# A change to a kernel

A Trainium2 kernel in raw Bass. Each change is traced through the code before it is run; then its result is given, and at the end why.

## The inputs

From the reference program:

~~~python
D_MODEL = 1024
BATCH = 1
SEQ = 256
DEPTH = 2
N_MIXERS = 2
SSM_EXPAND = 2
SSM_D_INNER = SSM_EXPAND * D_MODEL
SSM_HEADDIM = 64
SSM_N_HEADS = SSM_D_INNER // SSM_HEADDIM
SSM_N_GROUPS = 8
SSM_HEADS_PER_GROUP = SSM_N_HEADS // SSM_N_GROUPS
SSM_D_STATE = 128
SSM_CONV_K = 4
SSM_CHUNK = 128
SSM_CONV_DIM = SSM_D_INNER + 2 * SSM_N_GROUPS * SSM_D_STATE
SSM_IN_DIM = SSM_D_INNER + SSM_CONV_DIM + SSM_N_HEADS
ATTN_HEAD_DIM = 64
ATTN_N_HEADS = D_MODEL // (2 * ATTN_HEAD_DIM)
ATTN_V_DIM = 2 * ATTN_HEAD_DIM
ATTN_QKV_DIM = 3 * D_MODEL
ROT_DIM = ATTN_HEAD_DIM // 4
ROPE_THETA = 500000.0
Q_BLOCK = 128
MOE_GROUPS = 4
MOE_EXPERTS_PER_GROUP = 8
MOE_N_EXPERTS = MOE_GROUPS * MOE_EXPERTS_PER_GROUP
MOE_TOP_K = 2
MOE_D_FF = 512
MOE_BLOCK = 128
DEEPNORM_ALPHA = (2 * DEPTH) ** 0.25
DEEPNORM_BETA = (8 * DEPTH) ** -0.25
NORM_EPS = 1e-5
N_SSM_LAYERS = (DEPTH + N_MIXERS - 1) // N_MIXERS
N_ATTN_LAYERS = DEPTH // N_MIXERS
N_META = 16
EXPAND = 2
BLOCK = 128
def setup_inputs(seed=0):
    out = dict(first_inputs(seed))
    for name, value in second_inputs(seed + 1).items():
        if name != "x":
            out[name + "_2"] = value
    return out
def setup_inputs(seed=0):
    import zlib
    import numpy as np
    out = dict(_drawn_inputs(seed))
    spreads = {}
    factors = {'ssm_d': 5.437,
     'ssm_norm_w': 3.256,
     'attn_lam_k2': 3.53,
     'attn_subln_w': 5.825,
     'norm_g_2': 6.636,
     'mla_g_q_lat_2': 8.0,
     'mla_g_kv_lat_2': 8.0,
     'mla_g_qn_2': 8.0,
     'mla_g_kn_2': 8.0,
     'swa_g_qn_2': 8.0,
     'swa_g_kn_2': 8.0,
     'swa_sink_2': 8.0,
     'lru_b_a_2': 64.0,
     'lru_b_x_2': 63.924,
     'lru_conv_b_2': 8.0}
    for name, (base, spread) in spreads.items():
        noise = np.random.default_rng([zlib.crc32(name.encode()), seed]).standard_normal(out[name].shape)
        drawn = base * np.exp(spread * noise) if base else spread * noise
        out[name] = jnp.asarray(drawn.astype(out[name].dtype))
    for name, factor in factors.items():
        out[name] = (out[name] * factor).astype(out[name].dtype)
    return out
~~~

## The kernel

This version passes the check below. Parts that the changes do not touch are left out, as marked.

~~~python
import itertools
import math
from contextlib import ExitStack
import numpy as np
import concourse.bass as bass
from concourse import mybir
ALU = mybir.AluOpType
ACT = mybir.ActivationFunctionType
AXX = mybir.AxisListType.X
F32 = mybir.dt.float32
F32R = mybir.dt.float32r
BF16 = mybir.dt.bfloat16
# ... lines 13 to 20 left out
NE = 32
# ... lines 22 to 43 left out
    def __init__(self, sem, keys, after=None):
        self.sem, self.keys, self.raised, self.after = sem, list(keys), 0, after
# ... lines 46 to 69 left out
        before, self.gone[id(b)], self.at[key] = self.gone.get(id(b)), gone, b
# ... lines 71 to 87 left out
def bc(ap, axis, n):
# ... lines 89 to 91 left out
    return a.broadcast_to(s)
def area(t, at, shape):
    n = int(np.prod(shape))
    ap = t[:, at:at + n]
    if len(shape) == 2:
        ap = ap.rearrange("p (a b) -> p a b", a=shape[0])
    elif len(shape) == 3:
        ap = ap.rearrange("p (a b c) -> p a b c", a=shape[0], b=shape[1])
    elif len(shape) == 4:
        ap = ap.rearrange("p (a b c d) -> p a b c d", a=shape[0], b=shape[1], c=shape[2])
    return ap
class Arena:
    def __init__(self, t, size, at=0):
        self.t, self.size, self.at = t, size, at
    def __call__(self, *shape):
        n = int(np.prod(shape))
        assert self.at + n <= self.size, (self.at, n, self.size)
        a = area(self.t, self.at, shape)
        self.at += n
        return a
def build(nc, A, out):
    ctx = ExitStack()
    with ctx:
# ... lines 115 to 144 left out
        lnb = sb("lnb", [128, 2, 1024])
        with nc.sbuf_tensor("hr", [128, 2, 2, 1024], F32R) as hr:
            pass
        big = sb("big", [128, 16 * 272])
# ... lines 149 to 151 left out
        work = sb("work", [128, 7680])
# ... lines 153 to 172 left out
        consts, late, ln_in, small_in, stored = sem("consts"), sem("late"), sem("ln_in"), sem("small_in"), sem("stored")
# ... lines 174 to 180 left out
        ln_out = Sig(sem("ln_out"), [k + (i,) for k in NORMS for i in range(2)])
# ... lines 182 to 202 left out
        L2, P16 = range(2), range(NE // 2)
        rank_mm, ranked = sig("rank_mm", L2, range(2)), sig("ranked", L2, range(2))
        cnt_mm, flagged = sig("cnt_mm", L2), sig("flagged", L2)
        listed, tabled = sig("listed", L2, (-1, 0, 1) + tuple(range(2, NE // 2, 2))), then(acum_mm, L2)
        high_in, low_in = sig("high_in", L2), sig("low_in", L2)
        slot_mm, swt_in = sig("slot_mm", L2, P16), sig("swt_in", L2, P16)
        yh = Sig(sem("yh"), [(l, p, n) for l, p, n in each(L2, P16, range(2)) if n or p < NE // 2 - 1])
        gat_mm, xg0, xg1 = sig("gat_mm", L2, P16, range(2)), sig("xg0", L2, P16), sig("xg1", L2, P16)
# ... lines 211 to 214 left out
        ys0, ys1, spr_mm = sig("ys0", L2, P16), sig("ys1", L2, P16[:-1]), sig("spr_mm", L2, P16[:-1])
        last_mm = Sig(sem("last_mm"), [(l, n, t) for l, t, n in each(L2, range(2), range(2))])
# ... lines 217 to 319 left out
        MOE_CHUNKS = [(name, p, a) for p in range(NE // 2 - 2) for name in ("mg", "mu", "md") for a in range(2)] + [
            (name, p, a) for names in (("mg", "mu"), ("md",)) for p in (NE // 2 - 2, NE // 2 - 1) for name in names
# ... lines 322 to 344 left out
        ring.add(("lat", 0), 1, lat_mm(1, 0), E)
        ring.add(("lat", 1), 1, lat_mm(1, 1), E)
        ring.add(("eg", 0), 1, eg_mm(3), E)
        ring.add(("uq", 0), 1, pq_mm(1, 1), E)
        ring.add(("ukv",), 1, pk_mm(3, 1), E)
        ring.add(("uq", 1), 1, pq_mm(3, 1), E)
        ring.add(("eg", 1), 1, eg_mm(7), E)
        ring.add(("eg", 2), 1, eg_mm(11), E)
        ring.add(("sq", 0), 1, pq_mm(5, 2), E)
        ring.add(("skv",), 1, pk_mm(4, 2), E)
        ring.add(("eg", 3), 1, eg_mm(15), E)
        ring.add(("sq", 1), 1, pq_mm(7, 2), E)
        ring.add(("eo", 0, 0), 1, eo_mm(0, 0, 2, 0), E)
        for n, k0 in ((0, 8), (1, 0), (1, 8)):
            ring.add(("eo", n, k0), 1, eo_mm(n, k0, 1 if n and k0 else 2, 0), E)
        for cb in range(8):
            if cb == 0 or cb == 4:
                if cb == 0:
                    ring.add(("ow", 0), 1, og_mm(0, 1), E)
                ring.add(("lru", cb // 4), 1, lr_mm(cb + 3, 7), E)
            if cb < 7:
                ring.add(("ow", cb + 1), 1, og_mm(cb + 1, 1), E)
        ring.add(("oo", 0, 0), 1, oo_mm(1, 1, 256), E)
        ring.add(("oo", 0, 1), 1, oo_mm(1, 1, 256), E)
        ring.last(ring.chunks["lru", 1][0])
        ring.add(("oo", 1, 1), 1, oo_mm(1, 1, 256), E)
        ring.add(("oo", 1, 0), 1, oo_mm(1, 1, 256), E)
        ygT = area(big, 0, (16, 256))
        m = Arena(small, 704)
        dt, dtA, acum, nega, expa, dte = m(2, 32), m(2, 32), m(2, 32), m(32), m(2, 32), m(32)
        t1, t2 = m(2, 32), m(2, 32)
        ssq, rsg = m(4), m(4)
        wzdt = area(big, 0, (8, 288))
        def wo(hf, n):
            return kview(8, 512)(ring.view("wo", hf, n))
        def wflat(hf, n):
            return ring.view("wo", hf, n)[:, 0:3584]
        wsumv = ring.view("sum")[:, 0:3584]
        def ya(t, hf):
            return ygT[:, hf:14:2, t * 128:(t + 1) * 128]
        m = Arena(work, 7680)
        acT = m(256)[0:32]
        zs, cv, cs = m(2, 2, 256), m(4, 256), m(2, 4, 256)
        xdt, xD, yv = m(2, 256), m(2, 256), m(2, 256)
        dec = m(2, 4, 128)
        segr = lnb
        ysum = area(work, 2304, (7, 128))
        xde, Bl, S0 = m(256), m(128), m(256)
        m = Arena(small, 704)
        st, mv, rs_ = m(2, 2, 6), m(2, 2), m(2)
        m(2)
        gl, el, mk, rk, pick, tmp = m(2, 8), m(2, 32), m(2, 32), m(2, 32), m(2, 2, 32), m(2, 32)
        wg, oh = pick[:, 0], pick[:, 1]
        mx, mi, s4, mxg, shift = m(2, 8), m(2, 8), m(2, 8), m(2, 8), m(40)
        wres, wtmp = m(2, 32), m(2, 32)
        slot, wsl = m(2, 4), m(2)
        wsum = wtmp.rearrange("p t e -> p (t e)")[:, 0:40]
        m = Arena(work, 7680)
        m(1792)
        token, scaled = m(128).bitcast(BF16), m(128)
        xgT, sg, hs, hT = m(2, 8, 256), m(512), m(512), m(4, 128)
        hT15 = hs.rearrange("p (f s) -> p f s", f=4)
        xR = xgT[:, 1]
        ys = area(big, 0, (1024,))
        mst = small[:, 696:700]
        aside = [big[:, 0:2048], big[:, 2048:4096]]
# ... lines 411 to 417 stand in the diff
        mxs, sums, ss = [m(2, 2), m(2, 2)], [m(2, 2), m(2, 2)], m(4, 2)
        u4 = [m(2, 64) for _ in range(4)]
        m = Arena(work, 7680)
        qs, ks_, vs_ = m(2, 512), m(2, 512), [m(2, 512), m(2, 512)]
        ae = [m(2, 384), m(2, 384)]
        aT, osb = [m(3, 128), m(3, 128)], m(4, 2, 128)
        oT = area(big, 0, (8, 256))
        qT = [area(big, 2048, (4, 256)), area(big, 3072, (4, 256))]
        kT = [area(ring_t[:, NSLOT - 1, :], i * 1024, (4, 256)) for i in range(2)]
        m = Arena(small, 704)
        m(32)
        zss, zrs = m(3, 2), m(4)
        s2 = [m(3, 2), m(3, 2)]
        mxn, sm, esk = [m(3), m(3)], [m(3), m(3)], m(3)
        spl, sp2, sp3 = m(32), m(32), m(32)
# ... lines 433 to 439 stand in the diff
        lat, junk = area(work, m.at, (3, 704)), area(work, m.at + 2112, (384,))
        sqb_q, uq = m(3, 2, 192), m(3, 2, 64)
        es, pt = [m(3, 272), m(3, 272)], [m(3, 272), m(3, 272)]
        RQ, RK = m(3, 2, 64), m(3, 2, 64)
        tail = ring_t[:, NSLOT - 2:NSLOT, :].rearrange("p s n -> p (s n)")
        m = Arena(tail, 8192)
        UQ, UK = m(3, 2, 192), m(3, 2, 192)
        vb = [m(3, 2, 128), m(3, 2, 128)]
        QN, KN = [m(2, 272), m(2, 272)], [m(2, 272), m(2, 272)]
        QR, KR = [m(272), m(272)], [m(272), m(272)]
        QM, KM, VM = m(3, 4, 16), m(3, 4, 16), m(2, 128)
        yT = area(big, 0, (16, 272))
        rt = lnb[:, :, :].rearrange("p a b -> p (a b)")
        squares = [sqb_q, area(rt, 576, (3, 2, 192))]
        cM, sM = area(rt, 0, (3, 32)), area(rt, 96, (3, 32))
        cS, sS = area(rt, 192, (3, 64)), area(rt, 384, (3, 64))
        m = Arena(work, 7680)
        xc, sgt = [m(2, 272), m(2, 272)], [m(2, 272), m(2, 272)]
        rr, tu, hf = [m(2, 2, 272), m(2, 2, 272)], m(2, 2, 272), m(2, 2, 272)
        m = Arena(tail, 8192)
        ii, aa, tt = ([m(2, 2, 272), m(2, 2, 272)] for _ in range(3))
        ysum2 = m(6, 128)
        wsum2 = [lnb[:, :, :].rearrange("p a n -> p (a n)"), area(work, 6528, (1024,))]
        def oo(hf, n):
            return kview(8, 512)(ring.view("oo", hf, n))
        def oflat(hf, n, c0=0, c1=3072):
            return ring.view("oo", hf, n)[:, c0:c1]
        def yo(t, hf):
            return yT[:, hf:12:2, 16 + t * 128:144 + t * 128]
        def flat(x):
            return x.rearrange("p a b c -> p (a b c)")
        gate_b, up_b, th_b, row_b = ps[0], ps[1], ps[1], ps[2:4]
        BEHIND = {2: 1, 4: 2}
        def gat_b(s):
            return (gate_b, up_b) if s in BEHIND else row_b
        macc = [[ps[4], ps[5]], [ps[6], ps[7]]]
        oacc = {"p1": ps[2], "p6": ps[2], "p7": ps[2], "p5": ps[3], "c12": ps[3], "p3": ps[3],
                "p2": ps[7], "c11": ps[7], "c22": ps[5], "c21": ps[7], "p4": ps[7]}
        ab, eb, ob = Banks(ps), Banks(ps), Banks(ps)
        def tensor_warm(e, bank, n):
            for i in range(n):
                e.matmul(bank[:, :], identb, negU.rearrange("p a b -> p (a b)"), start=True, stop=True)
        def tensor_turn(e, s, t, n, bank):
            for k in range(4):
                i = e.transpose(bank[:, k * 128:k * 128 + 128], h[:, t, (4 * n + k) * 128:(4 * n + k + 1) * 128], ident)
            i.then_inc(*turned.up(s, t, n))
        rank_b, count_b = [ps[5]], [ps[4]]
        def tensor_in(e, g, part):
            i = g % 2
            wv = kview(8, 512)(ring.view("w", g))
            wb = kview(8, 512)(ring.view("BC", g // 2))
            half, j = part // 2, part % 2
            if half < 2:
                w0 = kview(8, 128)(ring.view("w", 0)[:, 1024 * j:1024 * j + 1024])
                lw = (wv[:, :, 256 + 128 * j:384 + 128 * j] if g else w0) if half == 0 else \
                    wb[:, :, 256 * j + 128 * i:256 * j + 128 * i + 128]
                if g == 0:
                    for ks in (range(4), range(4, 8)):
                        if half == 0:
                            e.wait_ge(first_in[j], 16)
                            e.wait_ge(x_in[ks[0] // 4], 16)
                        elif j == 0:
                            e.wait_ge(*(ring("BC", 0) if ks[0] else (bc_in, 16)))
                        last = project(e, ps[2 + half][:, j * 256:(j + 1) * 256], lambda k: lw[:, k, :],
                                       lambda k: xS[:, k, :], ks, start=ks[0] == 0, stop=ks[0] == 4)
                else:
# ... lines 506 to 533 left out
        def tensor_scan(e, g, part):
# ... lines 535 to 551 left out
            elif part == 1:
                if g == 0:
# ... lines 554 to 556 left out
                    for t in range(2):
                        b = ps[4 + t]
                        e.matmul(b[:, :], identb, negU.rearrange("p a b -> p (a b)"), start=True, stop=True)
                        for hh in range(4):
                            last = e.matmul(b[:, hh * 128:(hh + 1) * 128],
                                            dtA[:, t, hh:hh + 1].broadcast_to([128, 128]),
# ... lines 563 to 666 left out
        def tensor_gather(e, l, s, parts=(0, 1)):
# ... lines 668 to 672 left out
            for i in parts:
                b = gat_b(s)[i]
                if s == 0:
                    e.wait_ge(*ln_out(f"m{l}", 1, i))
                    tensor_gather_tile(e, 1, i).then_inc(*gat_mm.up(l, 0, i))
# ... lines 678 to 695 left out
                last.then_inc(*gat_mm.up(l, s, i))
# ... lines 697 to 706 left out
        OLD_ROWS = {(NE // 2 - 2, "mu", 0): (0, 0), (NE // 2 - 2, "mu", 1): (0, 1),
                    (NE // 2 - 1, "mg", 0): (1, 0), (NE // 2 - 1, "mg", 1): (1, 1)}
# ... lines 709 to 761 left out
        def tensor_down(e, l, p, ns=(0, 1)):
            e.wait_ge(*hT_in(l, p))
            hx_ = hT15 if p == NE // 2 - 1 else hT
            for n in ns:
# ... lines 766 to 776 left out
                b, s = row_b[n], 1 if p < 2 else 3 if p == 2 else min(p + 2, NE // 2 - 1)
# ... lines 778 to 790 left out
        def tensor_spread(e, l, p, parts=SUMS):
            e.wait_ge(*swt_in(l, p))
            if p == NE // 2 - 1:
# ... lines 794 to 803 left out
            if parts[-1] == (1, 1):
                last.then_inc(*spr_mm.up(l, p))
        def tensor_moe(e, l):
            tensor_gather(e, l, 0)
            for p in P16:
# ... lines 809 to 823 left out
                elif p < NE // 2 - 2:
# ... lines 825 to 829 left out
                elif p == NE // 2 - 2:
# ... lines 831 to 843 left out
            tensor_spread(e, l, NE // 2 - 1)
# ... lines 845 to 862 left out
        def crowded(e, l, body, own, keys, go, v):
            paired, turns = body is sync_crowded, body is tensor_crowded or body is scalar_crowded
            with e.If(v):
# ... lines 866 to 870 left out
                with e.Fori(0, NE // 2 if paired else NE) as i:
# ... lines 872 to 888 left out
        def tensor_crowded(e, l, i, x):
# ... lines 890 to 892 left out
            for t in range(2):
# ... lines 894 to 897 left out
                for f in range(4):
                    last = e.transpose(ps[2][:, f * 128:(f + 1) * 128], hx[:, f * 128:(f + 1) * 128], ident)
                last.then_inc(*xp.up(t, "T"))
                e.wait_ge(*xd(t, "hT"))
                for n in range(2):
                    project(e, macc[t][n][:, :], lambda f: hTx[:, f, :], lambda f: wdv[:, 4 * n + f, :],
                            range(4), start=False, stop=False).then_inc(*xp.up(t, f"d{n}"))
        def scalar_crowded(e, l, i, x):
            xp, xd, xa = Sig(x_pe, X_PE), Sig(x_dve, X_DVE), Sig(x_act, X_ACT)
            for t in range(2):
# ... lines 908 to 910 left out
                e.activation(gx, ps[0][:, :], ACT.Silu).then_inc(*xa.up(t))
        def vector_crowded(e, l, i, x):
            xp, xd, xa = Sig(x_pe, X_PE), Sig(x_dve, X_DVE), Sig(x_act, X_ACT)
            for t in range(2):
                e.wait_ge(*xa(t))
                e.wait_ge(*xp(t, "u"))
                e.tensor_tensor(hx, gx, ps[1][:, :], ALU.mult).then_inc(*xd.up(t, "x"))
                e.wait_ge(*xd(t, "x"))
                e.tensor_scalar(hx, hx, wres[:, t, 0:1], None, ALU.mult).then_inc(*xd.up(t, "h"))
                e.wait_ge(*xp(t, "T"))
                e.tensor_copy(hTx, ps[2][:, :].rearrange("p (f s) -> p f s", f=4)).then_inc(*xd.up(t, "hT"))
# ... lines 922 to 1539 left out
                    last = e.matmul(eb["oo", own][:, 0:w], yT[:, k, 16 + t * 128:144 + t * 128], oo(k % 2, n)[:, k // 2, c:c + w],
                                    start=own == "g" and k == 12, stop=k == ks[-1], skip_group_check=True)
                if ks[-1] == 15:
                    last.then_inc(*oo_mm.up(n, t, c))
        def tensor_odd(e):
            e.wait_ge(*zT_in(1, 0, 1))
            tensor_odd_first(e, "oc", 0, 144)
            tensor_rms(e, 1, 1)
            tensor_odd_first(e, "og", 0, 144)
            eb.give(eb["eo", 1, 1], eo_in(1, 1))
            e.wait_ge(*zT_in(1, 1, 1))
            tensor_odd_first(e, "oc", 144, 272)
            tensor_odd_first(e, "og", 144, 272)
            for cb in range(8):
                tensor_odd_gates(e, cb)
                if cb < 7:
                    tensor_odd_conv(e, cb + 1)
                    tensor_odd_gate(e, cb + 1)
            for name in SEVEN:
                tensor_odd_mix(e, name)
            e.wait_ge(*y_in(6))
            tensor_odd_late(e, (12, 13))
            e.wait_ge(*y_in(7))
            tensor_odd_late(e, (14, 15))
        def tensor(e):
            e.wait_ge(*zeroed("ones"))
            for i in range(14):
                e.matmul(ps[6][:, 0:128], ones[:, :], ones[:, :], start=True, stop=True)
            for part in range(4):
                tensor_in(e, 0, part)
            tensor_first_gate(e)
            e.wait_ge(ident_in, 16)
            for g in range(8):
                for part in range(4):
                    tensor_scan(e, g, part)
                    if g == 7:
                        tensor_mix(e, ("p1", "p5", "p2", "p6")[part])
                    elif part < 3:
                        tensor_in(e, g + 1, 2 * part)
                        if g + part == 0:
                            tensor_decay(e)
                        tensor_in(e, g + 1, 2 * part + 1)
            for name, t, n in (("c11", 0, 0), ("c22", 1, 1), ("c12", 0, 1), ("c21", 1, 0)):
                tensor_last_group(e, name, t, n)
            for name in ("p3", "p7", "p4"):
                tensor_mix(e, name)
            tensor_router(e, 0, (ps[0], ps[2]), (ps[1], ps[4]), ps[6])
            tensor_ranks(e, 0, rank_b[0], count_b[0], ps[6], ps[1])
            tensor_moe(e, 0)
            tensor_attention(e)
            ab.skip(3)
            banks = []
            for what in ("lg0", "lg1", "turn0", "turn1"):
                b, gone = ab.take((what,), routed(1))
                if gone:
                    e.wait_ge(*gone)
                banks.append(b)
            tensor_router(e, 1, banks[0:2], banks[2:4], ab["acc", 0, 0])
            rank_b.append(ab["acc", 0, 1])
            count_b.append(banks[3])
            tensor_ranks(e, 1, rank_b[1], count_b[1], ab["acc", 0, 0])
            tensor_moe(e, 1)
            tensor_even(e)
            tensor_odd(e)
        def scalar_turned(e, s, t, n, bank):
            e.wait_ge(*turned(s, t, n))
# ... lines 1606 to 1612 stand in the diff
                e.wait_ge(*mm_off(g - 2))
            e.activation(cs[:, g % 2], cv, ACT.Silu).then_inc(*cs_in.up(g))
        def scalar_z(e, g):
            e.wait_ge(*mm_z(g))
            if g > 1:
                e.wait_ge(*gated(g - 2))
            e.activation(zs[:, g % 2].rearrange("p t n -> p (t n)"), ps[7][:, :], ACT.Silu).then_inc(*zs_in.up(g))
        def scalar_rows(e, g):
            e.dma_start(segr[:, g % 2, :], acum_rows[4 * g:4 * g + 4].rearrange("h l -> (h l)").unsqueeze(0)
                        .broadcast_to([128, 1024])).then_inc(rows_in[g % 2], 16)
        def scalar_mamba(e):
            e.wait_ge(consts, 48)
            e.activation(nega, R("a_log"), ACT.Exp).then_inc(*nega_e.up(0))
            scalar_cs(e, 0)
            e.wait_ge(*dt_abs(0))
            e.activation(t1, t1, ACT.Exp, scale=-1.0).then_inc(*as_.up())
            e.wait_ge(*as_())
            e.activation(t2, t1, ACT.Ln, bias=1.0).then_inc(*dt_ln.up(0))
            e.wait_ge(*mm_z(0))
            e.activation(zs[:, 0, 0], ps[7][:, 0:256], ACT.Silu).then_inc(*as_.up())
            e.activation(zs[:, 0, 1], ps[5][:, 0:256], ACT.Silu).then_inc(*zs_in.up(0))
            e.wait_ge(*acT_in(0))
            e.dma_start(acum_rows, acT).then_inc(rows_out, 16)
            e.wait_ge(*dte_d(0))
            e.activation(dte, dte, ACT.Exp).then_inc(*as_.up())
            e.activation(expa, acum, ACT.Exp).then_inc(*expa_e.up(0))
            for g in range(8):
                e.wait_ge(*mm_cb(g))
                if g:
                    e.wait_ge(*mm_S(g - 1))
                e.copy(Bl, ps[1][:, 0:128]).then_inc(*Bl_in.up(g))
                for t in range(2):
                    e.wait_ge(*dec_d(g, t))
                    e.activation(dec[:, t], dec[:, t], ACT.Exp).then_inc(*dec_e.up(g, t))
                if g == 0:
                    e.wait_ge(rows_out, 32)
                    scalar_rows(e, 1)
                    scalar_rows(e, 2)
                elif g < 6:
                    scalar_rows(e, g + 2)
                elif g == 7:
                    load_ln(e, 0)
                e.wait_ge(*mm_S(g))
                e.copy(S0, ps[6][:, 0:256]).then_inc(*S0_in.up(g))
                e.wait_ge(*gated(g))
                e.activation(xD[:, 0], yv[:, 0], ACT.Square, accum_out=ssq[:, 0:1]).then_inc(*as_.up())
                e.activation(xD[:, 1], yv[:, 1], ACT.Square, accum_out=ssq[:, 1:2]).then_inc(*y_sq.up(g))
                if g < 7:
                    scalar_cs(e, g + 1)
                    scalar_z(e, g + 1)
                e.wait_ge(*tr_y(g))
                e.activation(ygT[:, 2 * g, :], ps[4][:, 0:256], ACT.Copy, scale=C("norm_w", 2 * g)).then_inc(*as_.up())
                e.activation(ygT[:, 2 * g + 1, :], ps[4][:, 256:512], ACT.Copy,
                             scale=C("norm_w", 2 * g + 1)).then_inc(*ygT_in.up(g))
            e.wait_ge(late, 64)
            e.wait_ge(*mm_off(6))
            e.wait_ge(*cs_in(7))
            e.activation(cv[0:16].rearrange("p a b -> p (a b)"), hm[0:16], ACT.Square, scale=1.0 / 32,
                         accum_out=mst[0:16, 0:1]).then_inc(*z_sq.up(0, 2))
            e.wait_ge(*z_rs(0, 2))
            e.activation(hm[0:16], hm[0:16], ACT.Copy, scale=mst[0:16, 0:1]).then_inc(*mz_in.up(0))
        def scalar_mixed(e, l, turn):
            for t in range(2):
                for n in range(2):
                    scalar_turned(e, f"m{l}", t, n, turn[n])
            if l == 0:
# ... lines 1679 to 1691 left out
        def scalar_gathered(e, l, s):
            e.wait_ge(*gat_mm(l, s, 1))
            e.copy(gathered(s, 1), gat_b(s)[1][:, :].rearrange("p (k n) -> p k n", k=4 if s < 2 else 2)
                   ).then_inc(*xg1.up(l, s))
        def scalar_rows_high(e, l, p):
            e.wait_ge(*swt_in(l, p))
            if p:
                e.wait_ge(*spr_mm(l, p - 1))
# ... lines 1700 to 1703 left out
        def scalar_moe(e, l):
            scalar_gathered(e, l, 0)
            for p in P16:
# ... lines 1707 to 1711 left out
                if p == NE // 2 - 1:
# ... lines 1713 to 1718 left out
                if p == 0 or 2 < p < NE // 2 - 2:
                    scalar_gathered(e, l, p + 2 if p else 1)
                if p == NE // 2 - 1:
                    e.wait_ge(*swt_in(l, p))
                    e.wait_ge(*spr_mm(l, p - 1))
# ... lines 1724 to 1728 left out
                elif p < NE // 2 - 2:
# ... lines 1730 to 1819 left out
        def scalar_square(e, s, t, n):
            e.wait_ge(*(eo_in(n, t) if s else ln_out("f1", t, n)))
            e.activation(zt[t][:, n * 512:(n + 1) * 512] if s else zjunk[2 * t + n], hrows(t)[:, n * 512:(n + 1) * 512], ACT.Square, scale=1.0 / 32,
# ... lines 1823 to 2147 left out
                if g < 7:
                    vector_conv(e, g + 1, 0)
                if g == 0:
                    for t in range(2):
                        e.wait_ge(*mm_seg(t))
                        e.tensor_tensor(dec[:, t], ps[4 + t][:, :].rearrange("p (h l) -> p h l", h=4),
                                        bc(acum[:, t, hs_], 2, 128), ALU.subtract).then_inc(*dec_d.up(g, t))
                e.wait_ge(*mm_cb(g))
                e.wait_ge(*Bl_in(g))
                for t in range(2):
                    e.wait_ge(*dec_e(g, t))
                    e.tensor_tensor(dec[:, t], dec[:, t], bc(ps[1][:, 128 + 128 * t:256 + 128 * t], 1, 4),
                                    ALU.mult).then_inc(*(vs.up() if t == 0 else dec_in.up(g)))
                if g < 7:
                    vector_conv(e, g + 1, 1)
                else:
                    vector_mix(e)
                e.wait_ge(*mm_y(g))
                if g:
                    e.wait_ge(*tr_y(g - 1))
                e.wait_ge(*xd_in(g))
                e.tensor_tensor(yv, ps[0][:, :].rearrange("p (t n) -> p t n", t=2), xD, ALU.add).then_inc(*yv_in.up(g))
                e.wait_ge(*mm_off(g))
                e.tensor_tensor(xde.rearrange("p (h q) -> p h q", h=4),
                                ps[6][:, 0:256].rearrange("p (h q) -> p h q", h=4),
                                bc(expa[:, 1, hs_], 2, 64), ALU.mult).then_inc(*off_in.up(g))
                e.wait_ge(*off_in(g))
                e.wait_ge(*yv_in(g))
                e.tensor_tensor(yv[:, 1], yv[:, 1], xde, ALU.add).then_inc(*vs.up())
                e.wait_ge(*vs())
                e.wait_ge(*zs_in(g))
                e.tensor_tensor(yv, yv, zs[:, i], ALU.mult).then_inc(*gated.up(g))
                e.wait_ge(*y_sq(g))
                e.tensor_scalar(rsg[:, 0:2], ssq[:, 0:2], 1.0 / 256, EPS1, ALU.mult, ALU.add).then_inc(*y_var.up(g))
                e.wait_ge(*gated(g))
                e.wait_ge(*y_rs(g))
                e.tensor_scalar(yv[:, 0], yv[:, 0], rsg[:, 0:1], None, ALU.mult).then_inc(*vs.up())
                e.tensor_scalar(yv[:, 1], yv[:, 1], rsg[:, 1:2], None, ALU.mult).then_inc(*y_norm.up(g))
        def vector_residual(e, t, n, acc, done):
            hh = h[:, t, n * 512:(n + 1) * 512]
            e.wait_ge(*done(t, n))
            e.scalar_tensor_tensor(out=hh, in0=hh, scalar=ALPHA, in1=acc[n][:, :], op0=ALU.mult,
                                   op1=ALU.add).then_inc(*vs.up())
        def vector_stats(e, t, n):
            e.wait_ge(*vs())
            e.bn_stats(st[:, t, n, :], h[:, t, n * 512:(n + 1) * 512]).then_inc(*vs.up())
        def vector_stats_sum(e, t, n, done):
            e.wait_ge(*done(t, n))
            e.bn_stats(st[:, t, n, :], macc[t][n][:, :]).then_inc(*vs.up())
        def vector_ln_sum(e, s, t, done):
            for n in range(2):
                vector_stats_sum(e, t, n, done)
            vector_ln_var(e, s, t)
            vector_ln_rest(e, s, t)
        def vector_ln(e, s, t, acc, done):
            for n in range(2):
                vector_residual(e, t, n, acc, done)
                vector_stats(e, t, n)
            vector_ln_var(e, s, t)
            vector_ln_rest(e, s, t)
        def vector_ln_var(e, s, t):
            e.wait_ge(*vs())
            e.bn_aggr(mv[:, t, :], st[:, t, :, :].rearrange("p a b -> p (a b)")).then_inc(*vs.up())
            e.wait_ge(*vs())
            e.tensor_scalar(rs_[:, t:t + 1], mv[:, t, 1:2], EPS1, None, ALU.add).then_inc(*ln_var.up(s, t))
        def vector_ln_gain(e, s, t):
# ... lines 2214 to 2227 stand in the diff
            vector_ln_bias(e, s, t)
        def vector_ln_mixed(e, l, acc, done):
            s = f"m{l}"
            w8 = work[:, 0:320].rearrange("p (k n) -> p k n", k=8)
            e.tensor_tensor(w8, wrt[:, l], bc(C(f"lb{l}", 0, 8), 2, 40), ALU.mult).then_inc(*vs.up())
            e.wait_ge(*vs())
            e.tensor_reduce(wsum, w8.rearrange("p k n -> p n k"), AXX, ALU.add).then_inc(*gained.up(l, "w"))
            if l == 0:
                vector_mixed_rows(e)
            else:
                vector_ln(e, s, 0, acc[0], done)
                for n in range(2):
                    vector_residual(e, 1, n, acc[1], done)
                    vector_stats(e, 1, n)
                vector_ln_var(e, s, 1)
            e.wait_ge(ln_in, 16 * (1 + 2 * l))
            for n in range(2):
                c_ = slice(512 * n, 512 * n + 512)
                e.scalar_tensor_tensor(out=h[:, 1, c_], in0=h[:, 1, c_], scalar=mv[:, 1, 0:1], in1=lnb[:, 0, c_],
                                       op0=ALU.subtract, op1=ALU.mult).then_inc(*gained.up(l, n))
        def vector_largest(e, t, x, mx):
            e.max(mx[:, t, :], x).then_inc(*vs.up())
            e.wait_ge(*vs())
            e.max_index(mi[:, t, :].bitcast(U32), mx[:, t, :], x).then_inc(*vs.up())
            e.wait_ge(*vs())
        def vector_route(e, l, bank):
            iota, ingroup = R("iota")[:, 0:32], R("ingroup")
            for t in range(2):
                at = mi[:, t, :].bitcast(U32)
                lg = bank[t][:, 0:40]
                e.wait_ge(*lg_mm(l, t))
                if t == 0:
                    e.tensor_copy(shift, bank[0][:, 128:168]).then_inc(*vs.up())
                    groups, experts = lg[:, 0:8], lg[:, 8:40]
                else:
                    e.wait_ge(*ln_rs(f"m{l}", 1))
                    groups, experts = gl[:, 1, :], tmp[:, 1, :]
                    e.scalar_tensor_tensor(out=groups, in0=lg[:, 0:8], scalar=rs_[:, 1:2],
                                           in1=shift[:, 0:8], op0=ALU.mult, op1=ALU.add).then_inc(*vs.up())
                    e.scalar_tensor_tensor(out=experts, in0=lg[:, 8:40], scalar=rs_[:, 1:2],
                                           in1=shift[:, 8:40], op0=ALU.mult, op1=ALU.add).then_inc(*vs.up())
                    e.wait_ge(*vs())
                vector_largest(e, t, groups, mxg)
                if t:
                    e.wait_ge(*rank_mm(l, 0))
                    vector_rank(e, l, 0)
                    vector_lists(e, l, 0, (0,))
                e.tensor_tensor(el[:, t, :], ingroup, bc(at[:, 0], 1, 32), ALU.not_equal).then_inc(*vs.up())
                e.wait_ge(*vs())
                e.scalar_tensor_tensor(out=el[:, t, :], in0=el[:, t, :], scalar=LOW, in1=experts, op0=ALU.mult,
                                       op1=ALU.add).then_inc(*vs.up())
                e.wait_ge(*vs())
                vector_largest(e, t, el[:, t, :], mx)
                e.tensor_tensor(pick[:, :, t, :], bc(iota, 1, 2), bc(at[:, 0:2], 2, 32), ALU.is_equal).then_inc(*vs.up())
                e.wait_ge(*vs())
                e.tensor_tensor(mk[:, t, :], pick[:, 0, t, :], pick[:, 1, t, :], ALU.add).then_inc(*chosen.up(l, t))
                if t == 0:
                    e.tensor_scalar(gl[:, 0, 0:4], lg[:, 0:4], mxg[:, 0, 0:1], None, ALU.subtract).then_inc(*vs.up())
        def vector_subs(e, l):
            e.tensor_scalar(gl[:, 1, 0:4], gl[:, 1, 0:4], mxg[:, 1, 0:1], None, ALU.subtract).then_inc(*g_sub.up(l))
            e.tensor_tensor(s4[:, :, 3], mx[:, :, 1], mx[:, :, 0], ALU.subtract).then_inc(*e_sub.up(l))
        def vector_gates(e, l):
            e.wait_ge(*g_exp(l))
            e.tensor_reduce(s4[:, :, 1], gl[:, :, 0:4], AXX, ALU.add).then_inc(*vs.up())
            e.wait_ge(*vs())
            e.wait_ge(*e_exp(l))
# ... lines 2294 to 2311 left out
        def vector_lists(e, l, s, tiles=(0, 1)):
            iota64 = R("iota")[:, 0:64]
            if s > 4:
                e.wait_ge(*gat_mm(l, s - 3, 1))
# ... lines 2316 to 2339 left out
        def vector_rows(e, l, p, n):
            if p == NE // 2 - 1:
                e.wait_ge(*dn_mm(l, p, n))
                e.wait_ge(*spr_mm(l, p - 1))
# ... lines 2344 to 2351 left out
        def vector_gathered(e, l, s):
            e.wait_ge(*gat_mm(l, s, 0))
            e.tensor_copy(gathered(s, 0), gat_b(s)[0][:, :].rearrange("p (k n) -> p k n", k=4 if s < 2 else 2)
                          ).then_inc(*xg0.up(l, s))
        def vector_moe(e, l):
# ... lines 2357 to 2376 left out
            for p in P16:
# ... lines 2378 to 2395 left out
                if p + 2 < NE // 2:
                    vector_gathered(e, l, 1 if p == 0 else p + 2)
                if p + 1 < NE // 2:
                    vector_slots(e, l, p + 1)
                if p % 2 and p + 3 < NE // 2:
                    vector_lists(e, l, p + 3)
                if p == NE // 2 - 1:
# ... lines 2403 to 2407 left out
                elif p < NE // 2 - 2:
# ... lines 2409 to 2570 left out
        def vector_norm(e, i, u, between=()):
            T = 2 if 0 < u < 4 else 3
# ... lines 2573 to 2592 left out
            c_, s_ = bc(ct[:, 0:T], 2, 2), bc(st_[:, 0:T], 2, 2)
            f = squares[i].rearrange("p t j d -> p (t j d)")
            v = [area(f, k * 384, (3, 2, half))[:, 0:T] for k in range(3)] + [uq[:, 0:T, :, 0:half]]
            e.wait_ge(small_in, 32)
            e.tensor_tensor(v[0], x1, c_, ALU.mult).then_inc(*vs.up())
            e.tensor_tensor(v[1], x2, s_, ALU.mult).then_inc(*vs.up())
            e.tensor_tensor(v[2], x1, s_, ALU.mult).then_inc(*vs.up())
            e.tensor_tensor(v[3], x2, c_, ALU.mult).then_inc(*vs.up())
# ... lines 2601 to 2869 left out
        def gpsimd(e):
# ... lines 2871 to 2873 left out
            for t in range(2):
                pool_rsqrt(e, rs_[:, t:t + 1], ln_var("m0", t), ln_rs.up("m0", t))
            for t in range(2):
                pool_rsqrt(e, rs_[:, t:t + 1], ln_var("f0", t), ln_rs.up("f0", t))
            for hg, hp in each(range(2), range(2)):
                pool_rsqrt(e, ss[:, 2 * hp:2 * hp + 2, :], sl_var(hg, hp), sl_rs.up(hg, hp))
            for t in range(2):
                pool_rsqrt(e, rs_[:, t:t + 1], ln_var("m1", t), ln_rs.up("m1", t))
            pool_rsqrt(e, rs_[:, 0:1], ln_var("f1", 0), ln_rs.up("f1", 0))
# ... lines 2883 to 2891 left out
            pool_rsqrt(e, rs_[:, 1:2], ln_var("f1", 1), ln_rs.up("f1", 1))
# ... lines 2893 to 2896 left out
            e.memset(pt[0][:, 2, :], 0.0).then_inc(*gs.up())
            e.wait_ge(*gs())
            e.memset(pt[1][:, 2, :], 0.0).then_inc(*padded.up(0))
            for u in range(5):
                T = 2 if 0 < u < 4 else 3
                if u:
                    pool_rsqrt(e, s2[0][:, 0:T], nr_var(0, u), nr_rs.up(0, u))
                else:
                    pool_rsqrt(e, s2[0], nr_var(0, 0), nr_rs.up(0, 0))
                if u < 4:
                    e.wait_ge(*kp_in(0))
                    e.wait_ge(*pk_mm(u, T - 1))
                    e.tensor_copy(UK[:, 0:T, :, 128:192], bc(kp[:, 0:T], 2, 2)).then_inc(*kp_u.up(u))
                pool_rsqrt(e, s2[0][:, 0:T], nr_var(1, u), nr_rs.up(1, u))
            for u in range(5, 8):
                pool_rsqrt(e, s2[0], nr_var(0, u), nr_rs.up(0, u))
            for t in (2, 0, 1):
                pool_rsqrt(e, zrs[:, t:t + 1], z_var(1, t), z_rs.up(1, t))
            for cb in range(8):
                e.wait_ge(*lr_in(cb, 7))
                e.wait_ge(*oc_in(cb, 1))
                e.tensor_tensor(ii[cb % 2], ii[cb % 2], bc(xc[cb % 2], 2, 2), ALU.mult).then_inc(*ix_in.up(cb))
        def sync_load(e, w, *key):
            if ring.before(*key):
                e.wait_ge(*ring.before(*key))
            e.dma_start(ring.view(*key)[:, 0:w.shape[-1]], w).then_inc(ring(*key)[0], 16)
        def sync_part(e, w, c, landed, *key):
            e.dma_start(ring.view(*key)[:, c], w[:, c]).then_inc(landed, 16)
        def sync_aside(e, w, gone, halves=(0, 1), place=aside, landed=aside_in):
            e.wait_ge(*gone)
            for half in halves:
                e.dma_start(place[half], w[:, 2048 * half:2048 * half + 2048]).then_inc(landed, 16)
        def sync_moe(e, l):
            weights = {"mg": A["wg"], "mu": A["wu"], "md": A["wd"]}
            for name, p, a in MOE_CHUNKS:
                    if (name, p, a) not in ASIDE:
                        w = weights[name]
                        if (name, p, a) == ("md", 1, 0) and l:
                            sync_aside(e, A["wg"][l, 0, 1], sc_mm(7, 1), (1,))
                        if (name, p, a) == ("mg", 2, 0):
                            if l:
                                sync_aside(e, A["wg"][l, 0, 1], ao_mm(1, 1, 1), (0,))
                            else:
                                sync_aside(e, A["wg"][l, 0, 1], out_mm("p4"))
                            sync_aside(e, A["wu"][l, 0, 1], lg_mm(l, 1), (0,), beside, beside_in)
                            if l == 0:
                                e.wait_ge(*z_mm(0, 2, 0))
                                sync_part(e, A["wg"][EARLY[1:]], slice(3072, 4096), ring(*EARLY)[0], *EARLY)
                            sync_aside(e, A["wu"][l, 0, 1], ln_out(f"m{l}", 1, 1), (1,), beside, beside_in)
                        if (name, p, a) == ("mg", 2, 1):
                            sync_aside(e, A["wd"][l, 0, 1], gate_mm(l, 0, 1))
                        if (name, l, p, a) == EARLY:
                            e.wait_ge(*ring.before(*EARLY))
                            sync_part(e, w[l, p, a], slice(0, 3072), ring(*EARLY)[0], *EARLY)
                            continue
                        if (name, p, a) == PARTED:
                            for half in range(2):
                                e.wait_ge(*gate_mm(l, 1, half - 1))
                                sync_part(e, w[l, p, a], slice(2048 * half, 2048 * half + 2048), ring(name, l, p, a)[0],
                                          name, l, p, a)
                        elif name == "md" and (p, a) in HALVED:
                            e.wait_ge(*ring.before(name, l, p, a))
                            sync_part(e, w[l, p, a], slice(0, 2048), half_in[p, a][0], name, l, p, a)
                            if (p, a) == HALVED[-1]:
                                sync_part(e, w[l, p, a], slice(2048, 3072), quarter_in, name, l, p, a)
                                sync_part(e, w[l, p, a], slice(3072, 4096), ring(name, l, p, a)[0], name, l, p, a)
                            else:
# ... lines 2964 to 2970 stand in the diff
            e.wait_ge(*dn_mm(l, NE // 2 - 1, 1))
            crowded(e, l, sync_crowded, None, None, x_go_sp, e.value_load(flag(l)))
        def sync(e):
            for j in range(2):
                half = slice(1024 * j, 1024 * j + 1024)
                e.dma_start(xl[:, half], A["xT"][:, half]).then_inc(x_in[j], 16)
                e.dma_start(ring.view("w", 0)[:, half], A["w_x0"][j]).then_inc(first_in[j], 16)
            sync_part(e, A["w_bc"][0], slice(0, 2048), bc_in, "BC", 0)
            sync_part(e, A["w_bc"][0], slice(2048, 4096), ring("BC", 0)[0], "BC", 0)
            e.dma_start(col[:, :], A["col"]).then_inc(consts, 16)
            e.dma_start(row[:, :], A["row"].broadcast_to([128, NROW])).then_inc(consts, 16)
            e.dma_start(cB[:, :, :].bitcast(U16), A["cB"]).then_inc(consts, 16)
            e.dma_start(wzdt.rearrange("p k n -> p (k n)"), A["w_z0dt"]).then_inc(ring("w", 0)[0], 16)
            e.dma_start(cF[:, :, :], A["cF"]).then_inc(ident_in, 16)
            for g in range(1, 8):
                sync_load(e, A["w_xz"][g - 1], "w", g)
                if g == 1:
                    e.dma_start(hm[0:16], A["meta"]).then_inc(late, 16)
                    e.dma_start(posi[:, :], A["pos"]).then_inc(late, 16)
                    e.dma_start(wrt[:, :, :, :].rearrange("p l k n -> p (l k n)"), A["wr"]).then_inc(late, 16)
                    e.dma_start(swm[:, :, :].bitcast(U16), A["swm"]).then_inc(late, 16)
                if g == 4:
                    e.wait_ge(*mm_conv(0, 1))
                    for t in range(2):
                        e.dma_start(h[:, t, :], A["x"][0, t * 128:t * 128 + 128, :]).then_inc(x_in[0], 16)
                if g % 2 == 0:
                    sync_load(e, A["w_bc"][g // 2], "BC", g // 2)
            for hf, n, _ in WO:
                sync_load(e, A["ssm_out"][2 * hf + n], "wo", hf, n)
            sync_moe(e, 0)
            for hg, w in QKV_LOADS:
                sync_load(e, A["w_qkv"][3 * hg + w], "qkv", hg, w)
                if (hg, w) == (1, 0):
                    sync_crowds(e, 0)
            for n in range(2):
                sync_load(e, A["attn_out"][n], "ao", n)
            sync_moe(e, 1)
            if ring.before("lat", 0):
                e.wait_ge(*ring.before("lat", 0))
            sync_part(e, A["w_lat0"], slice(0, 2048), bc_in, "lat", 0)
            sync_part(e, A["w_lat0"], slice(2048, 4096), ring("lat", 0)[0], "lat", 0)
            sync_load(e, A["w_lat1"], "lat", 1)
            sync_load(e, A["w_eg"][0], "eg", 0)
            sync_load(e, A["w_uq"][0], "uq", 0)
            sync_load(e, A["w_ukv"], "ukv")
            sync_crowds(e, 1)
            sync_load(e, A["w_uq"][1], "uq", 1)
            sync_load(e, A["w_eg"][1], "eg", 1)
            sync_load(e, A["w_eg"][2], "eg", 2)
            sync_load(e, A["w_sq"][0], "sq", 0)
            sync_load(e, A["w_skv"], "skv")
            sync_load(e, A["w_eg"][3], "eg", 3)
            sync_load(e, A["w_sq"][1], "sq", 1)
            for n in range(2):
                for k0 in (0, 8):
                    sync_load(e, A["even_out"][k0 // 4 + n], "eo", n, k0)
            for cb in range(8):
                if cb == 0:
                    sync_load(e, A["w_odd"][0], "ow", 0)
                if cb % 4 == 0:
                    sync_load(e, A["w_lru"][cb // 4], "lru", cb // 4)
                if cb < 7:
                    sync_load(e, A["w_odd"][cb + 1], "ow", cb + 1)
            for hf, n in ((0, 0), (0, 1), (1, 1), (1, 0)):
                sync_load(e, A["odd_out"][2 * hf + n], "oo", hf, n)
            e.wait_ge(stored, 80)
# ... lines 3037 to 3052 left out
def host_layout(I):
# ... lines 3054 to 3109 left out
    D["lnp"] = c(np.stack([np.stack([I["ln_mix_g"][0], I["ln_mix_b"][0]]), np.stack([I["ln_ffn_g"][0], I["ln_ffn_b"][0]]),
# ... lines 3111 to 3161 left out
    I = {k: np.asarray(v) for k, v in inputs.items()}
# ... lines 3163 to 3173 left out
~~~

## The check

Each version is built for the chip and then run in the instruction-level simulator with its race detector on. The run must end, and the outputs must be finite and agree with the reference within bounds. A version can fail by a data race, a semaphore race, a deadlock, NaN or inf, wrong values, a read of memory that it has not written, or a refusal by the build. The simulator fills memory that was never written with NaN and refuses most reads of bytes that still belong to an earlier tile.

## Change 1, to the kernel above

~~~diff
--- before.py
+++ after.py
@@ -411,7 +411,8 @@
         beside = [xgT[:, 1].rearrange("p k n -> p (k n)"), lnb[:, :, :].rearrange("p a n -> p (a n)")]
         def rows_of(s, t):
             return sr[:, s // 2 % 2, t, 128 * (s % 2):128 * (s % 2) + 128]
-        gx, hx, hTx = area(big, 2048, (512,)), area(big, 2560, (512,)), area(big, 3072, (4, 128))
+        gx, hx, hTx = area(work, 2048, (512,)), area(work, 2560, (512,)), area(work, 3072, (4, 128))
+        lnf = area(big, 1024, (2, 1024))
         m = Arena(small, 704)
         cosT, sinT, ang, a2 = m(2, 8), m(2, 8), m(2, 8), m(2, 8)
         pf, lp, lam = m(2), m(2), m(4)
@@ -433,7 +434,7 @@
         zt = [area(work, 4608 + t * 1024, (1024,)) for t in range(3)]
         xTu = [area(work, 4608 + t * 1024, (8, 128)) for t in range(2)]
         zdiag = [area(work, 6656 + t * 128, (128,)) for t in range(2)]
-        zjunk = [area(big, 1024 + i * 512, (512,)) for i in range(4)]
+        zjunk = [area(big, 3072, (512,)), area(big, 3584, (512,)), lnb[:, 1, 0:512], lnb[:, 1, 512:1024]]
         m = Arena(work, 7680)
         kp = m(3, 64)
         cqT, ckT = m(3, 384), m(2, 384)
@@ -1606,7 +1607,7 @@
             e.copy((xR if s[0] == "m" else xT)[:, 4 * n:4 * n + 4, t * 128:(t + 1) * 128],
                    bank[:, :].rearrange("p (k t) -> p k t", k=4)).then_inc(*xT_in.up(s, t, n))
         def load_ln(e, i):
-            e.dma_start(lnb[:, :, :], A["lnp"][i:i + 1, :, :].broadcast_to([128, 2, 1024])).then_inc(ln_in, 16)
+            e.dma_start(lnf if i % 2 else lnb[:, :, :], A["lnp"][i:i + 1, :, :].broadcast_to([128, 2, 1024])).then_inc(ln_in, 16)
         def scalar_cs(e, g):
             e.wait_ge(*conv(g, 1))
             if g > 1:
@@ -2214,14 +2215,15 @@
             e.wait_ge(ln_in, 16 * {"m0": 1, "f0": 2, "m1": 3, "f1": 4}[s])
             for n, c_ in enumerate((slice(0, 512), slice(512, 1024))):
                 e.scalar_tensor_tensor(out=h[:, t, c_], in0=macc[t][n][:, :] if s[0] == "f" else h[:, t, c_],
-                                       scalar=mv[:, t, 0:1], in1=lnb[:, 0, c_],
+                                       scalar=mv[:, t, 0:1], in1=(lnf if s[0] == "f" else lnb)[:, 0, c_],
                                        op0=ALU.subtract, op1=ALU.mult).then_inc(*vs.up())
         def vector_ln_bias(e, s, t, ns=(0, 1)):
             e.wait_ge(*vs())
             e.wait_ge(*ln_rs(s, t))
             for n in ns:
                 c_ = slice(512 * n, 512 * n + 512)
-                e.scalar_tensor_tensor(out=h[:, t, c_], in0=h[:, t, c_], scalar=rs_[:, t:t + 1], in1=lnb[:, 1, c_],
+                e.scalar_tensor_tensor(out=h[:, t, c_], in0=h[:, t, c_], scalar=rs_[:, t:t + 1],
+                                       in1=(lnf if s[0] == "f" else lnb)[:, 1, c_],
                                        op0=ALU.mult, op1=ALU.add).then_inc(*ln_out.up(s, t, n))
         def vector_ln_rest(e, s, t):
             vector_ln_gain(e, s, t)
@@ -2964,7 +2966,7 @@
                                 sync_part(e, w[l, p, a], slice(2048, 4096), ring(name, l, p, a)[0], name, l, p, a)
                         else:
                             sync_load(e, w[l, p, a], name, l, p, a)
-            e.wait_ge(*spr_mm(l, NE // 2 - 2))
+            e.wait_ge(*gat_mm(l, NE // 2 - 1, 1))
             load_ln(e, 2 * l + 1)
         def sync_crowds(e, l):
             e.wait_ge(*flagged(l))
~~~

### Trace

1. The diff, hunk by hunk.
   - Hunk 1: `gx, hx, hTx` move from `big` 2048–3584 to `work` 2048–3584. New view `lnf` covers `big` 1024–3072 as (2, 1024).
   - Hunk 2: `zjunk` moves from `big` 1024–3072 to `big` 3072–4096 (entries 0, 1) and `lnb[:, 1]` (entries 2, 3).
   - Hunk 3: `load_ln` writes `lnf` for odd `i` and `lnb` for even `i`. The semaphore is still `ln_in`, +16.
   - Hunk 4: the gain and bias steps read `lnf` when `s[0] == "f"`, else `lnb`.
   - Hunk 5: the load of index 2l+1 waits for `gat_mm(l, 15, 1)` instead of `spr_mm(l, 14)`.

2. Shapes and legality. `area(big, 1024, (2, 1024))` gives [128, 2, 1024], the shape of `A["lnp"][i:i+1].broadcast_to([128, 2, 1024])`. It ends at 3072 of 4352 columns. Slices `lnf[:, 0, c_]` are [128, 512], like the old `lnb` slices. The other operands are PSUM `macc` or `h` and a [128, 1] scalar, so at most one tensor input is PSUM. All start at partition 0. `zjunk` entries 2 and 3 are [128, 512], matching the 512-column slice of `hrows(t)`. Nothing is allocated.

3. Does each LN read the buffer that its load filled? Indices 0..3 match m0, f0, m1, f1 through `{"m0": 1, "f0": 2, "m1": 3, "f1": 4}`. Index 0 is loaded by `scalar_mamba` into `lnb`; 1 and 3 come from `sync_moe` with l = 0 and 1, into `lnf`. `vector_ln_mixed` reads `lnb[:, 0, c_]` only for m names. The printed f path reads `lnf` in both steps, so writer and reader names agree. The issue of index 2 is not printed.

4. The count on `ln_in`. Load 1 must not fill the 16 that m0 waits for. Gather 0 waits `ln_out(f"m{l}", 1, i)`, which follows the m bias, which follows the `ln_in` wait. `gat_mm(l, 15, 1)` is later on TensorE, so load 1 starts after load 0 has landed and been read, and load 3 likewise after m1. Values 16, 32, 48, 64 keep their order, provided load 2 still follows f0.

5. Can the new wait hang? `gat_mm` has keys (l, p, i) and `last.then_inc(*gat_mm.up(l, s, i))` ends each part, so the waits are 32 for l = 0 and 64 for l = 1. Sync has issued every MoE weight by then. The printed gather lines name no dependency on `lnf`. Attention and later loads stood behind a wait in this place before as well. No cycle appears.

6. Does the earlier load hit `aside`? `aside` is `big` 0–4096 and holds `A["wg"][l, 0, 1]`, then `A["wd"][l, 0, 1]` after `gate_mm(l, 0, 1)`. Both belong to pair 0. The gather for 15 is raised late: `s` is 1 for p < 2, 3 for p = 2, then `min(p + 2, 15)`, first reaching 15 at p = 13. The Trainium skill's TensorE page says MATMULs start and complete in program order, so pair 0's reads are over by then.

7. Does it hit the row buffer? `ys = area(big, 0, (1024,))` is columns 0–1023 and `lnf` starts at 1024. Adjacent, not overlapping.

8. What else lives in `big`? `with nc.sbuf_tensor("hr", [128, 2, 2, 1024], F32R) as hr: pass` stands just before `big`, so `hr` is freed and may share up to 4096 of `big`'s columns. If so, `lnf` would lie on `hr[:, 0, 1]` and `hr[:, 1, 0]`. Could MoE still read `hr` after gather 15? The writers and readers of `hr` are left out, as are the uses of `OLD_ROWS` for pairs 14 and 15. If gathers are its last readers, the semaphore of the final one is exactly the needed wait; a later reader would make the load a race. The printed lines do not show such a reader. This stays the main uncertainty.

9. Crowded scratch. `work` 2048–3584 lies inside `xgT[:, 0]` (2048–4096); `scaled` ends at 2048, `xR` starts at 4096, and `sg`, `hs`, `hT` lie from 6144 up. Crowded work on sync starts after `dn_mm(l, 15, 1)`, when TensorE has passed every gate and up matmul that reads `xgT`. `gx` is written by ScalarE from `ps[0]`, a crowded product; `hx` from `gx` after `xa`; `hTx` after `xp(t, "T")`. Each is written before it is read. The move is also required: the old `hx` would have overwritten `lnf`, which is loaded before the crowded work and read after it, in the f LN.

10. Attention after f0. `oT` is `big` 0–2048 and `qT[0]` is 2048–3072, both over `lnf`. Their data needs `xT`, turned from the f0 output, and `ln_out` is raised by the bias instruction that last reads `lnf`. For tile 0 alone, q could be ready before tile 1's bias; the order of VectorE there is not printed. A full `oT` needs keys of both tiles.

11. `zjunk` after f1. Entries 0 and 1 are written after `ln_out("f1", 0, n)` at `big` 3072–4096, outside `lnf`, so tile 1 still finds its gain and bias. Entries 2 and 3 fill `lnb` flat 1024–2048 after `ln_out("f1", 1, n)`. `lnb`'s m1 rows and the `beside` weights of pair 0 are spent by then.

12. Does `lnb` row 1 hold anything else live? `cM, sM, cS, sS` end at flat 576, outside it. `squares[1]` is 576–1728 and overlaps both new entries. `vector_norm` works on `[0:T]` tiles of projections of the scaled z, and scaling tile 1 needs the sum that these same ACTIVATEs accumulate. So the junk write precedes that data path. `wsum2[0]` belongs to the odd block's end.

13. `yT` covers `big` 0–4352. Its values come out of the even block, behind z of all tiles, hence behind every f1 bias read and every `zjunk` write.

14. Weighing. Among the printed views at or beside `lnf`, these are clear of it or ordered: `ys` by address, crowded scratch by the move, `aside` by TensorE order, `zjunk` by its new place. The riskiest access is the DMA into `big` 1024–3072 behind `e.wait_ge(*gat_mm(l, NE // 2 - 1, 1))`, which closes the gathers but not an unseen later reader of `hr`. The forecast is a pass; a data race there is the likeliest alternative.

Verdict before the run: it passes the check (chance of passing: 66 in 100).

### Result

The version passed the check. It also gave the right result on a Trainium2 chip.

## Why change 1 passed

A near version failed with a data race:

~~~text
RaceCondition: Single-core race (core 0)
WRITE(big) without proper synchronization with prior op READ(big) which is PE instruction #3530, but this WRITE is only synchronized with PE instructions through #3529.
Prior Instruction I-5013 :  PE Matmult wait:S[ys0]>=32 out=[dt.float32@ps6_set:[[512, 128], [1, 512]]] in=[dt.float32@big_set:[[4352, 128], [1, 512]], dt.float32@swt_set+384:[[512, 128], [1, 128]]] start_tensor_calc=False stop_tensor_calc=True tile_size=(128, 128) tile_position=(0, 0)  update:S[last_mm]++1
[cut]
~~~

From that version to this one:

~~~diff
--- before.py
+++ after.py
@@ -435,5 +435,5 @@
         xTu = [area(work, 4608 + t * 1024, (8, 128)) for t in range(2)]
         zdiag = [area(work, 6656 + t * 128, (128,)) for t in range(2)]
-        zjunk = [area(big, i, (512,)) for i in (0, 512, 3072, 3584)]
+        zjunk = [area(big, 3072, (512,)), area(big, 3584, (512,)), lnb[:, 1, 0:512], lnb[:, 1, 512:1024]]
         m = Arena(work, 7680)
         kp = m(3, 64)
~~~

The place most easily broken is the discarded output of the f1 Squares. `scalar_square` writes `zjunk[2 * t + n]` once `ln_out("f1", t, n)` is raised, so tile 0's two Squares may run while tile 1 is still unfinished. Tile 1 still needs the `ys` rows (`big` 0–1024) for its last spread matmuls, and `lnf` (`big` 1024–3072) for gain and bias.

`zjunk = [area(big, 3072, (512,)), area(big, 3584, (512,)), lnb[:, 1, 0:512], lnb[:, 1, 512:1024]]` keeps tile 0 clear of both; tile 1's entries go to `lnb`, which the f step no longer reads.

The near version put entry 0 at column 0 and entry 1 at 512. The message shows a Matmult into `ps6`, which is `macc[1][0]` (tile 1, half 0). It waits for `ys0` at 32 (layer 1, pair 15), reads 512 columns at `big`'s start and raises `last_mm`. The write is ordered only through #3529, the instruction just before. The writer is not named, but the two versions differ only in the `zjunk` line, and of its entries only `zjunk[0]` lay on columns 0–511: it is tile 0's Square.

The deciding rule is in the code and the message: `ln_out` of tile 0 does not order tile 1's read of `ys`. The version that passed also gave the right result on the chip.

The trace in hindsight. Step 11 decided most of it: it places `zjunk` entries 0 and 1 at `big` 3072–4096, outside `lnf`, while tile 1 still needs gain and bias. The other half, `ys` still being read for tile 1, was not tied to `zjunk`; step 7 sets `ys` only against `lnf`, although its range 0–1023 suffices. 

Step 8's open doubt about a later reader of `hr` rested on left-out lines, and the pass settles it for the simulator, as it does step 4's proviso on load 2 and step 10's VectorE order. Step 6's reading of `s` in `tensor_down`, and step 12's account of `vector_norm`, also rested on partly unseen code.

To carry over. When discarded output moves to a new place in a shared buffer, check what the other tile's instructions still read there: a per-tile signal such as `ln_out("f1", 0, n)` does not show that tile 1's matmuls have finished with `ys`.
